# A change to a kernel

A Trainium2 kernel in Tile. Each change is traced through the code before it is run; then its result is given, and at the end why.

## The inputs

From the reference program:

~~~python
D_MODEL = 1024
BATCH = 1
SEQ = 512
DEPTH = 1
D_MIX = D_MODEL
CONV_W = D_MIX // 4
LRU_W = (D_MIX - CONV_W) // 2
GLA_V = D_MIX - CONV_W - LRU_W
CONV_K = 31
LRU_CONV_K = 4
LRU_BLOCKS = 6
LRU_BW = LRU_W // LRU_BLOCKS
LRU_C = 8.0
GLA_HEADS = 4
GLA_DV = GLA_V // GLA_HEADS
GLA_DK = GLA_DV // 2
GLA_RANK = 16
GLA_TAU = 16.0
GLA_CHUNK = 64
IN_WIDTH = 2 * CONV_W + 2 * LRU_W + 2 * GLA_HEADS * GLA_DK + GLA_V + GLA_RANK + GLA_V
N_GROUPS = 4
EXPERTS_PER_GROUP = 4
TOP_K = 2
D_EXPERT = D_MODEL // 2
EPS = 1e-6
DEPTH_2 = 2
GRID_W = 64
NA_HEADS = 8
NA_HEAD_DIM = 64
NA_WIN_ROWS = 8
NA_WIN_COLS = 16
NA_QCOL_BLOCK = NA_WIN_COLS
NA_KCOL_BLOCK = 2 * NA_WIN_COLS
SW_HEADS = 8
SW_KV_HEADS = 2
SW_HEAD_DIM = 64
SW_WINDOW = 128
SW_BLOCK = 128
REL_BUCKETS = 32
REL_MAX_DIST = 128
D_FF = 2816
N_BRANCHES = 2
NEG = -1e30
NA_WIDTH = NA_HEADS * NA_HEAD_DIM
SW_Q_WIDTH = SW_HEADS * SW_HEAD_DIM
SW_KV_WIDTH = SW_KV_HEADS * SW_HEAD_DIM
_drawn_inputs = setup_inputs
def setup_inputs(seed=0):
    out = dict(first_inputs(seed))
    for name, value in second_inputs(seed + 1).items():
        if name != "x":
            out[name + "_2"] = value
    return out
def setup_inputs(seed=0):
    import zlib
    import numpy as np
    out = dict(_drawn_inputs(seed))
    spreads = {}
    factors = {'g_mix': 6.214,
     'conv_dw_b': 7.455,
     'conv_ln_g': 8.0,
     'conv_ln_b': 8.0,
     'lru_conv_b': 6.082,
     'lru_b_a': 8.0,
     'lru_b_i': 8.0,
     'gla_b_gate': 8.0,
     'gla_norm_g': 8.0,
     'g_ffn': 5.124,
     'b_route_group': 8.0,
     'b_route_expert': 8.0,
     'mix_norm_2': 4.49,
     'b_gate_2': 8.0,
     'na_q_norm_2': 8.0,
     'na_k_norm_2': 8.0,
     'na_rpb_2': 5.418,
     'sw_q_norm_2': 8.0,
     'sw_k_norm_2': 8.0,
     'sw_sink_2': 8.0,
     't5_rel_table_2': 8.0}
    for name, (base, spread) in spreads.items():
        noise = np.random.default_rng([zlib.crc32(name.encode()), seed]).standard_normal(out[name].shape)
        drawn = base * np.exp(spread * noise) if base else spread * noise
        out[name] = __import__('jax').numpy.asarray(drawn.astype(out[name].dtype))
    for name, factor in factors.items():
        out[name] = (out[name] * factor).astype(out[name].dtype)
    return out
~~~

## The kernel

This version passes the check below. Parts that the changes do not touch are left out, as marked.

~~~python
import itertools
import math
from contextlib import ExitStack
import numpy as np
import concourse.bacc as bacc
import concourse.bass as bass
import concourse.tile as tile
from concourse import mybir
from concourse.bass_utils import run_bass_kernel_spmd
F32 = mybir.dt.float32
F32R = mybir.dt.float32r
I32 = mybir.dt.int32
AF = mybir.ActivationFunctionType
OP = mybir.AluOpType
AX = mybir.AxisListType
PSUM = bass.MemoryType.PSUM
DRAM = bass.MemoryType.DRAM
EPS = 1e-6
NEG = -1e30
P = 128
S = 512
D = 1024
KT = D // P
MT, MR, MB = 19, 3, 8
ORDER = "c0 q1 v l0 q0 r1 c1 r2 r2 r1 g r0 w l2 l1 r0 k w o"
NL = 2
FF = 22
FH = 11
def _ap(a, off, dims):
    return bass.AP(tensor=a.tensor, offset=a.offset + off, ap=[list(d) for d in dims])
class K:
    def __init__(self, ctx, tc, A):
        self.tc, self.nc, self.A = tc, tc.nc, A
        pool = lambda name, bufs, **kw: ctx.enter_context(tc.tile_pool(name=name, bufs=bufs, **kw))
        self.cpool = pool("const", 1)
        self.xpool = pool("x", 1)
        self.wpool = pool("w", 1)
        self.spool = pool("small", 4)
        self.pspool = pool("ps", 1, space=PSUM)
        self.dpool = pool("dram", 1, space=DRAM)
        self.n = 0
        nc = self.nc
        self.ident = self.const([P, P], "ident")
        nc.gpsimd.memset(self.ident, 0.0)
        nc.gpsimd.affine_select(self.ident, self.ident, pattern=[[1, P]], compare_op=OP.not_equal,
                                fill=1.0, base=0, channel_multiplier=-1)
        self.ones_d = self.const([P, 1], "ones_d")
        nc.vector.memset(self.ones_d, 1.0 / D)
        self.ones = self.const([P, P], "ones")
        nc.gpsimd.memset(self.ones, 1.0)
        self.head_ones = self.const([P, 2], "head_ones")
        nc.vector.memset(self.head_ones, 0.0)
        for i in range(2):
            nc.vector.memset(self.head_ones[64 * i:64 * i + 64, i:i + 1], 1.0 / 64)
    def nm(self, s):
        self.n += 1
# ... lines 57 to 59 left out
    def phase(self, ctx, name, tiles, raws=0):
        self.tpool = ctx.enter_context(self.tc.tile_pool(name=name, bufs=1, reuse_waits="tile"))
        self.tbufs, self.raws, self.nraw = tiles, raws, 0
        return self.tpool
    def t(self, dt=F32, name="t"):
        return self.tpool.tile([P, 512], dt, name=self.nm(name), tag="t", bufs=self.tbufs)
    def after(self, *ins):
        ctx = ExitStack()
        for i in ins:
            ctx.enter_context(self.tc.issue_after(i.ins))
        return ctx
    def xt(self, dt=F32):
        return self.xpool.tile([P, 512], dt, name=self.nm("x"), tag="x", bufs=13)
# ... lines 73 to 75 left out
    live = {}
    def free(self, tag, n=1):
        self.live[tag] -= n
    def ps(self, tag, held=False):
        if held:
            self.live[tag] = self.live.get(tag, 0) + 1
        return self.pspool.tile([P, 512], F32, name=self.nm(tag), tag=tag, bufs=self.PS[tag])
    def weights(self, src, width=2048):
        return self.convert(self.raw(src, width), width)
    def convert(self, raw, width=2048, parts=2):
# ... lines 86 to 88 left out
        for n in range(parts):
            c = slice(n * width // parts, (n + 1) * width // parts)
            nc.scalar.copy(hi[:, c], raw[:, c])
            nc.vector.tensor_tensor(lo[:, c], raw[:, c], hi[:, c].bitcast(F32), op=OP.subtract)
        return hi, lo
    def raw(self, src, width=2048):
        n = self.nraw % (3 + self.raws)
        self.nraw += 1
        pool, bufs = (self.wpool, 3) if n < 3 else (self.tpool, self.raws)
        raw = pool.tile([P, 2048], F32, name=self.nm("raw"), tag="raw", bufs=bufs)
        self.nc.sync.dma_start(raw[:, :width], src)
        return raw
    def mm3(self, out, lhs, rhs, first, last):
        mm = self.nc.tensor.matmul
        mm(out, lhsT=lhs[0], rhs=rhs[0], start=first, stop=False)
        mm(out, lhsT=lhs[0], rhs=rhs[1], start=False, stop=False)
        mm(out, lhsT=lhs[1], rhs=rhs[0], start=False, stop=last)
# ... lines 106 to 133 left out
class Interleave:
# ... lines 135 to 151 left out
    def run(self):
        k = self.k
        ok = lambda c: c[1] is None or k.live.get(c[1][0], 0) + c[1][1] <= k.PS[c[1][0]]
        while self.chains or self.fills:
# ... lines 156 to 159 left out
            elif self.fills:
                try:
                    cost = next(self.fills[0])
                except StopIteration:
                    self.fills.pop(0)
# ... lines 165 to 175 left out
def block2(k, x, l, out=None, first=None):
    nc, A = k.nc, k.A
# ... lines 178 to 194 left out
    def spread(y):
        ps = k.ps("pt")
# ... lines 197 to 200 left out
        nc.scalar.copy(r, ps)
        return r
    def first_scale(squares):
# ... lines 204 to 212 left out
        ps = k.ps("pt")
        for j, a in enumerate((squares[-1], gained)):
# ... lines 215 to 224 left out
        ps = k.ps("pt")
# ... lines 226 to 230 left out
    def ffn(pre, final, first=None):
# ... lines 232 to 243 left out
        else:
            hi, lo, ssum = norm_operands(k.g2[pre][:, l])
# ... lines 246 to 248 left out
        def evacuate(pg, pu, hid):
# ... lines 250 to 255 left out
            nc.scalar.copy(h, u)
            nc.vector.tensor_tensor(o, u, h.bitcast(F32), op=OP.subtract)
            hid.append((h, o))
        for half in range(2):
            hid = []
            for f in range(half * FH, (half + 1) * FH):
                whi, wlo = ready.pop(0) if ready else k.weights(gu[l, f])
                pg, pu = (k.ps("o"), k.ps("o")) if f == 2 else (k.ps("mm"), k.ps("s"))
                for i in range(KT):
# ... lines 265 to 277 left out
                    if (f, i) == (2, 0):
                        r = next(rs)
                        while todo:
                            evacuate(*todo.pop(0), hid)
# ... lines 282 to 287 left out
                if first and f == 2:
                    r1 = next(rs)
                if first and 2 < f < 3 + KT:
                    d = f - 3
                    y = k.xt()
                    nc.vector.scalar_tensor_tensor(y, x[d], first.v["g_final"][:, d:d + 1], r1, op0=OP.mult, op1=OP.mult)
                    x[d] = y
            for d in range(KT):
                whi, wlo = k.weights(dn[l, half, d], FH * P)
                ps = k.ps("mm")
# ... lines 298 to 300 left out
                y = k.xt()
# ... lines 302 to 332 left out
    def softmax_tail(p, lo, hi, nmx, sm, col):
        nc.scalar.activation(p[:, lo:hi], p[:, lo:hi], AF.Exp, bias=nmx[:, col:col + 1],
                             accum_out=sm[:, col:col + 1])
    def na_bias(h):
        raw = k.tpool.tile([P, 272], F32, name=k.nm("braw"), tag="braw", bufs=2)
        nc.gpsimd.dma_start(raw, k.na_src[l * 8 + h].rearrange("j r c n -> (j r c) n"))
        b = k.tpool.tile([P, 3, 4, 8, 8], F32, name=k.nm("bna"), tag="bna", bufs=2)
        for ty, off, order in ((0, 16, ((0, 4, 0),)), (1, 8, ((0, 1, 3), (1, 4, 0))), (2, 0, ((0, 4, 0),))):
            src = raw[:, off:off + 256].rearrange("p (r s c) -> p s r c", r=8, s=4)
# ... lines 342 to 346 left out
    def transposed(grp, evac):
        pt = k.ps("pt", True)
        for a, src in enumerate(grp):
# ... lines 350 to 352 left out
        (nc.scalar.copy if evac else nc.vector.tensor_copy)(pT[:, :w], pt[:, :w])
        k.free("pt")
        return pT
    def na_head(h, q, kk, vt, b, po, done):
# ... lines 357 to 359 left out
        for pair in range(2):
# ... lines 361 to 363 left out
            for c2 in range(2):
# ... lines 365 to 370 left out
                else:
                    g1, g2 = (4, 1) if cb == 1 else (6, 3)
                    nc.tensor.matmul(ps[:, o:o + 64], lhsT=lhs, rhs=kk[half, 64 * g1:64 * g1 + 64],
                                     start=True, stop=True)
                    nc.tensor.matmul(ps[:, o + 64:o + 256], lhsT=lhs, rhs=kk[half, 64 * g2:64 * g2 + 192],
# ... lines 376 to 410 left out
    def split(ps, view=None):
        h, o = k.t(F32R, "oh"), k.t(F32R, "ol")
        if view is None:
            nc.scalar.copy(h, ps)
            nc.vector.tensor_tensor(o, ps, h.bitcast(F32), op=OP.subtract)
        else:
            src = nat(ps)
            nc.scalar.copy(per(h), src)
            nc.vector.tensor_tensor(per(o), src, per(h.bitcast(F32)), op=OP.subtract)
        return h, o
    def sw_head(hq, q, kk, vt, po, done):
# ... lines 422 to 444 left out
        nc.scalar.activation(sk, mx, AF.Exp, bias=sink)
# ... lines 446 to 453 left out
        for c0 in range(0, len(chunks), 4):
            grp = chunks[c0:c0 + 4]
            yield "pt", 1
            pT = transposed([pp[n][:, P * j:P * j + P] for n, _, j, _ in grp], c0 != 4)
            yield 0.5, 0.9
            for a, (n, kb, j, nj) in enumerate(grp):
# ... lines 460 to 463 left out
    def mix():
        hi, lo, ssum = norm_operands(k.g2["mix"][:, l])
# ... lines 466 to 472 left out
            ps = k.ps("mm", True)
# ... lines 474 to 491 left out
        def na_ready(i):
            if ("q", i) in st and ("k", i) in st:
                bias = [na_bias(h) for h in (2 * i, 2 * i + 1)]
                il.chain(heads(i, None, None, None, ona, na_head,
                               [(h, st["q", i], st["k", i], vt, b) for h, b in zip((2 * i, 2 * i + 1), bias)], None))
# ... lines 497 to 510 left out
        def values(vn):
# ... lines 512 to 517 left out
            nc.scalar.copy(vs, pt)
# ... lines 519 to 522 left out
        def fill():
# ... lines 524 to 526 left out
                ps = k.ps("mm", True)
# ... lines 528 to 555 left out
            for n in range(2, 17):
# ... lines 557 to 559 left out
                for j in range(2):
# ... lines 561 to 576 left out
                    else:
# ... lines 578 to 580 left out
                        nc.scalar.activation(g, g, AF.Tanh, scale=0.5, bias=k.hbgate[:, l * 16 + i:l * 16 + i + 1])
# ... lines 582 to 594 left out
            ps = k.ps("mm", True)
# ... lines 596 to 602 left out
        for d in range(KT):
# ... lines 604 to 611 left out
            nc.scalar.copy(h, m)
            nc.vector.tensor_tensor(o, m, h.bitcast(F32), op=OP.subtract)
            mg.append((h, o))
        for d in range(KT):
            if d % 2 == 0:
                blk = k.weights(A["wout2"][l, d // 2])
            ps = k.ps("mm")
# ... lines 619 to 621 left out
            y = k.xt()
# ... lines 623 to 625 left out
    mix()
    ffn("ffn2", out is not None)
def block2_consts(k, first):
    nc, A = k.nc, k.A
    k.g2 = {}
    for n in ("ffn1", "mix", "ffn2"):
        k.g2[n] = k.const([P, 2, KT], "g2" + n)
        nc.sync.dma_start(k.g2[n], A["g2_" + n])
    gf = first.v["g_final"]
    k.final_g2 = k.const([P, KT], "final_g2")
    nc.vector.tensor_tensor(k.final_g2, gf, k.g2["ffn1"][:, 0], op=OP.mult)
# ... lines 637 to 645 left out
    nc.sync.dma_start(k.sink, _ap(A["sink"], 0, [[0, P], [1, 16]]))
# ... lines 647 to 654 left out
    nc.sync.dma_start(oh[:32], A["t5_onehot"])
    msk = k.t(name="t5mask")
    nc.sync.dma_start(msk[:8], _ap(A["sw_mask"], 0, [[0, 8], [1, 512]]))
    ps = k.ps("pt")
    nc.tensor.matmul(ps[:8], lhsT=tab, rhs=oh[:32], start=True, stop=True)
    vec = k.t(name="t5vec")
    nc.vector.tensor_tensor(vec[:8], ps[:8], msk[:8], op=OP.add)
    line = k.dpool.tile([8, 512], F32, name="sw_vec", tag="sw_vec")
    nc.sync.dma_start(line, vec[:8])
    k.sw_src = k.dpool.tile([8, P, 384], F32, name="sw_src", tag="sw_src")
    nc.sync.dma_start(k.sw_src, _ap(line, 127, [[512, 8], [-1, P], [1, 384]]))
def na_windows(k):
    k.na_src = k.dpool.tile([16, 2, 8, 8, 272], F32, name="na_src", tag="na_src")
    for j in range(2):
        for c in range(8):
            k.nc.gpsimd.dma_start(k.na_src[:, j, :, c, :],
                                  _ap(k.A["na_rpb"], 255 - 8 * j - c, [[544, 16], [-32, 8], [1, 272]]))
class Block1:
    def __init__(self, k, ctx):
        self.k, self.nc, self.A = k, k.nc, k.A
        nc = self.nc
        self.vec = k.const([P, VEC_W], "vec")
        nc.scalar.dma_start(self.vec, self.A["vec"])
        self.v = {n: self.vec[:, a:a + w] for n, (a, w) in VEC.items()}
    def row(self, off, n):
        t = self.k.t(name="row")
        self.nc.gpsimd.dma_start(t[:, :n], _ap(self.A["rows"], off, [[0, P], [1, n]]))
        return t
    def mix(self):
        k, nc, A, v = self.k, self.nc, self.A, self.v
        with ExitStack() as ctx:
            self._mix(k.phase(ctx, "mix", 41))
            with self.k.tc.manual_schedule(engines={mybir.EngineType.PE}):
                self.out_project()
                self.route()
    def _mix(self, pool):
        k, nc, A, v = self.k, self.nc, self.A, self.v
        il = Interleave(k)
        self.x = x = [[None, None] for _ in range(4)]
        for h in range(2):
            for t in range(4):
                x[t][h] = k.xt()
                nc.sync.dma_start(x[t][h], A["x"][P * t:P * t + P, 512 * h:512 * h + 512])
        self.moe_consts()
        wa, wi, wm = k.t(name="wa"), k.t(name="wi"), k.t(name="wm")
        nc.scalar.dma_start(wa[:, :384], A["mats"][:, 0:384])
        nc.scalar.dma_start(wi[:, :384], A["mats"][:, 384:768])
        nc.scalar.dma_start(wm[:, :416], A["mats"][:, 768:1184])
        self.wroute = wm[:, 256:416].rearrange("p (k n) -> p k n", n=20)
        cact = k.const([P, KT], "cact")
        nc.scalar.activation(cact, v["c"], AF.Silu)
        ss = k.small([P, 8], "ss", bufs=2)
        for t in range(4):
            for h in range(2):
                j = k.t(name="sq")
                nc.scalar.activation(j, x[t][h], AF.Square, accum_out=ss[:, 2 * t + h:2 * t + h + 1])
        s4 = k.small([P, 4], "s4")
        nc.vector.tensor_tensor(s4, ss[:, 0:8:2], ss[:, 1:8:2], op=OP.add)
        r = k.inv_sqrt(s4, 4, "rs", scale=1.0 / D)
        xT = []
        xn = []
        for t in range(4):
            xn.append([])
# ... lines 718 to 721 left out
        for i in range(KT):
# ... lines 723 to 726 left out
            nc.scalar.copy(o, pt)
            xT.append(o)
        acc = [k.t(name="acc") for _ in range(4)]
        for i in range(KT):
            if i < 3:
                raw = k.raw(A["ada0"][i])
            else:
                raw = k.wpool.tile([P, 2048], F32R, name=k.nm("ada"), tag=("hi", "lo")[i % 2], bufs=3).bitcast(F32)
                nc.sync.dma_start(raw, A["ada0"][i])
            for q in range(4):
                src = raw[:, 512 * q:512 * q + 512]
# ... lines 738 to 743 left out
        for j in (*range(8, 16), *range(8)):
            nc.tensor.matmul(pm[:, j:j + 1], lhsT=acc[j // 4][:, P * (j % 4):P * (j % 4) + P], rhs=k.ones[:, 0:1],
# ... lines 746 to 748 left out
        nc.scalar.copy(mod[:, 0:8], pm[:, 0:8])
        hi, lo = [], []
        for i in range(KT):
            g, b = mod[:, 8 + i:9 + i], mod[:, i:i + 1]
            h, o = k.t(F32R, "xh"), k.t(F32R, "xl")
            last_a = nc.scalar.activation(h, xT[i], AF.Identity, scale=g, bias=b)
# ... lines 755 to 773 left out
        def taps(x, w, n, bias):
            u = k.t(name="u")
            nc.vector.tensor_scalar(u, x, w[:, n - 1:n], bias, op0=OP.mult, op1=OP.add)
# ... lines 777 to 789 left out
        def conv_norm():
# ... lines 791 to 817 left out
            for i in range(2):
                nc.vector.tensor_tensor(us[i], us[i], ps, op=OP.mult)
                th, z = k.t(name="th"), k.t(name="z")
                nc.scalar.activation(th, us[i], AF.Tanh, scale=lnh[:, i:i + 1], bias=lnh[:, 2 + i:3 + i])
# ... lines 822 to 845 left out
        def lru_x(i, ps):
            x3 = k.t(name="x3")
            nc.scalar.copy(x3, ps)
# ... lines 849 to 851 left out
        def lru_y(i, ps):
            y, w, th = k.t(name="y"), k.t(name="w"), k.t(name="th")
            nc.scalar.activation(w, ps, AF.Square)
            nc.scalar.copy(y, ps)
# ... lines 856 to 861 left out
        def lru(i, xc):
# ... lines 863 to 868 left out
            ra, gi, th, a = (k.t(name="lr") for _ in range(4))
            nc.scalar.activation(ra, pa, AF.Sigmoid, bias=v["lru_b"][:, i:i + 1])
            nc.scalar.activation(gi, pi, AF.Sigmoid, bias=v["lru_b"][:, 3 + i:4 + i])
# ... lines 872 to 901 left out
        nc.gpsimd.dma_start(norm_g[:, :384], _ap(A["rows"], ROW_NORM_G, [[0, P], [1, 384]]))
        def gla_in(key, ps):
            t = k.t(name="qk")
            nc.scalar.copy(t, ps)
# ... lines 906 to 916 left out
        def gla():
# ... lines 918 to 930 left out
            for p in range(2):
                y, n = kd[p]
                nc.scalar.activation(n, n, AF.Ln, bias=1.0)
# ... lines 934 to 953 left out
            for h in range(4):
                p, hh = divmod(h, 2)
                rows = slice(64 * hh, 64 * hh + 64)
                yield "s", 1
                ps = k.ps("s", True)
                for t in range(4):
                    c = slice(P * t, P * t + P)
                    nc.tensor.matmul(ps[:, c], lhsT=ki[p][rows, c], rhs=qi[p][rows, c], start=True, stop=True)
# ... lines 962 to 972 left out
            for p in range(2):
# ... lines 974 to 978 left out
                (nc.scalar.copy if p else nc.vector.tensor_copy)(o, pt)
# ... lines 980 to 985 left out
            for p in range(2):
                yield "s", 2
                kv = [k.ps("s", True) for _ in range(2)]
                for t in range(4):
                    for par in range(2):
                        pr = slice(64 * par, 64 * par + 64)
                        for hh in range(2):
                            rows = slice(64 * hh, 64 * hh + 64)
                            h = 2 * p + hh
                            nc.tensor.matmul(kv[par][rows, 96 * t:96 * t + 96],
# ... lines 996 to 998 left out
                for c in range(7):
                    for hh in range(2):
                        rows = slice(64 * hh, 64 * hh + 64)
                        e = slice(96 * hh, 96 * hh + 96)
                        src = kv[c % 2][rows, 96 * (c // 2):96 * (c // 2) + 96]
                        if c == 0:
                            nc.vector.tensor_copy(st[rows, 0, e], src)
                        else:
                            nc.vector.scalar_tensor_tensor(st[rows, c, e], st[rows, c - 1, e], dec[p][rows, c:c + 1],
# ... lines 1008 to 1013 left out
            for t in range(4):
# ... lines 1015 to 1027 left out
                nc.scalar.copy(o[:, :384], po[:, :384])
# ... lines 1029 to 1054 left out
            ps = k.ps("mm", True)
# ... lines 1056 to 1061 left out
            ps = k.ps("mm", True)
# ... lines 1063 to 1077 left out
        def qk_in(i):
            with k.after(last_a, last_v):
                blk = k.weights(W[2 + i])
            for j, n in enumerate("qk"):
                gla_in((n, i), fm(blk, j))
                yield 5.2
        def v_in():
            blks = [k.weights(WT[i], 1536) for i in range(2)]
            for t in range(4):
                ps = tm(blks, t)
                o = k.t(name="vt")
                nc.scalar.copy(o[:, :384], ps[:, :384])
                k.free("mm")
                vt.append(o)
                yield 3.9
        def lru_in(b):
            blk = k.weights(W[4 + b])
            for j in range(2):
                n = 2 * b + j
                (lru_y if n > 2 else lru_x)(n % 3, fm(blk, j))
                yield 5.2
        def gates():
            blks = [k.weights(WT[i], 1536) for i in range(2, 4)]
            for t in range(4):
                out_gate(t, tm(blks, t))
                yield 3.9
        with k.after(last_p):
            na_windows(k)
        def consts():
            block2_consts(k, self)
            yield 0
        self.rows, self.cact = {}, cact
        parts = {"c0": conv(0), "c1": conv(1), "q0": qk_in(0), "q1": qk_in(1), "v": v_in(), "l0": lru_in(0),
                 "l1": lru_in(1), "l2": lru_in(2), "g": gates(), "k": consts(), "w": self.router(), "o": self.out_first(mixed)}
        for i, n in enumerate(("gt1", "sh2", "g2")):
            parts[f"r{i}"] = self.ada_row(n)
        step = lambda g: (yield next(g))
        for n in ORDER.split():
            il.fill(parts[n] if ORDER.split().count(n) == 1 else step(parts[n]))
        il.run()
        self.mixed = mixed
    def ada_sum(self, ps, raw, kt, stop=True):
        self.nc.tensor.matmul(ps, lhsT=self.cact[:, kt:kt + 1].to_broadcast([P, P]), rhs=raw, start=kt == 0,
                              stop=stop and kt == KT - 1)
    def ada_row(self, name):
        k, nc, A = self.k, self.nc, self.A
        s = ("gt1", "sh2", "g2").index(name)
        self.rows[name] = []
        for h in range(2):
            b = self.row((2 * s + h) * 512, 512)
            ps = k.ps("mm", True)
            for q in range(2):
                raw = k.raw(A["ada1"][2 * s + h, q])
                for i in range(4):
                    self.ada_sum(ps, raw[:, 512 * i:512 * i + 512], 4 * q + i)
            o = k.t(name="mrow")
            nc.vector.tensor_tensor(o, ps, b, op=OP.add)
            k.free("mm")
            if name == "g2":
                g = self.row(ROW_G_FFN + 512 * h, 512)
                nc.vector.scalar_tensor_tensor(o, o, 1.0, g, op0=OP.add, op1=OP.mult)
            self.rows[name].append(o)
            yield 7.0
    def gt2_row(self):
        k, nc, A = self.k, self.nc, self.A
        self.gt2 = [k.ps("s") for _ in range(2)]
        def load(n):
            raws = [k.t(name="ada") for _ in range(4)]
            for i, raw in enumerate(raws):
                nc.sync.dma_start(raw, A["ada1"][6 + n // 2, n % 2][:, 512 * i:512 * i + 512])
            return raws
        bias = k.t(name="bias"), k.t(name="bias")
        for h in range(2):
            nc.sync.dma_start(bias[h][0:1], _ap(A["rows"], (6 + h) * 512, [[1, 1], [1, 512]]))
        raws = [load(0), load(1)]
        yield
        for n in range(4):
            for i, raw in enumerate(raws.pop(0)):
                self.ada_sum(self.gt2[n // 2], raw, 4 * (n % 2) + i, False)
                if i == 3 and n < 2:
                    raws.append(load(n + 2))
                yield
            if n % 2:
                nc.tensor.matmul(self.gt2[n // 2], lhsT=k.ones[0:1, :], rhs=bias[n // 2][0:1], start=False, stop=True)
                yield
    def router(self):
        k, nc = self.k, self.nc
        line = k.dpool.tile([2, D], F32, name="row2", tag="row2")
        for j, n in enumerate(("g2", "sh2")):
            for h in range(2):
                nc.gpsimd.dma_start(line[j:j + 1, 512 * h:512 * h + 512], self.rows[n][h][0:1])
        cols = k.small([P, 2, KT], "cols", bufs=1)
        nc.gpsimd.dma_start(cols, _ap(line, 0, [[1, P], [D, 2], [P, KT]]))
        w, u = (k.t(name="wr2")[:, :160].rearrange("p (k n) -> p k n", n=20) for _ in range(2))
        wide = lambda j: cols[:, j, :, None].to_broadcast([P, KT, 20])
        nc.vector.tensor_tensor(u, self.wroute, wide(1), op=OP.mult)
        nc.vector.tensor_tensor(w, self.wroute, wide(0), op=OP.mult)
        shift = k.small([P, 20], "shift", bufs=1)
        nc.vector.tensor_reduce(shift, u.rearrange("p k n -> p n k"), axis=AX.X, op=OP.add)
        self.wroute = w
        yield 0
        ps = k.ps("o", True)
        nc.tensor.matmul(ps[:, :20], lhsT=k.ones, rhs=shift, start=True, stop=True)
        nc.vector.tensor_tensor(self.brow, self.brow, ps[:, :20], op=OP.add)
        k.free("o")
        yield 0.2
    def out_first(self, mixed):
        k = self.k
        self.out_blks = [k.weights(self.A["wout"][0, q]) for q in range(2)]
        self.out_ps = [k.ps("mm", True) for _ in range(2)]
        todo = list(range(KT))
        while todo:
            i = next((i for i in todo if mixed[i]), None)
            if i is None:
                yield None
                continue
            todo.remove(i)
            for t, ps in enumerate(self.out_ps):
                self.out_mm(ps, mixed[i], i, t, len(todo) == KT - 1, not todo)
            yield 1.3
        k.free("mm", 2)
    def out_mm(self, ps, z, i, t, first, last):
        tk, c = slice(P * t, P * t + P), slice((i % 4) * 512, (i % 4 + 1) * 512)
        self.k.mm3(ps, [a[:, tk] for a in z], [a[:, c] for a in self.out_blks[i // 4]], first, last)
    def out_project(self):
        k, nc, A, x, mixed, rows = self.k, self.nc, self.A, self.x, self.mixed, self.rows
        v = nc.vector
        ss = k.small([P, 8], "ss", bufs=2)
        self.hrows = k.dpool.tile([S, D], F32, name="moe_h", tag="moe_h")
        self.lg = k.small([P, 4, 20], "lg", bufs=1)
        part = k.small([P, 4, 20], "lgpart", bufs=1)
        pl = k.ps("o")
        self.spare = self.gt2_row()
        def turned(t, h):
            pt = k.ps("pt")
            for i in range(4):
                nc.tensor.transpose(pt[:, P * i:P * i + P], x[t][h][:, P * i:P * i + P], k.ident)
            xT = k.t(name="hT")
            nc.scalar.copy(xT, pt)
            return xT
        def logits(t, h, xT):
            ps = pl[:, 80 * h + 20 * t:80 * h + 20 * t + 20]
            for i in range(4):
                nc.tensor.matmul(ps, lhsT=xT[:, P * i:P * i + P], rhs=self.wroute[:, 4 * h + i, :], start=i == 0,
                                 stop=i == 3)
            return ps
        def norm(t):
            s1 = k.small([P, 1], "s1")
            v.tensor_tensor(s1, ss[:, 2 * t:2 * t + 1], ss[:, 2 * t + 1:2 * t + 2], op=OP.add)
            return k.inv_sqrt(s1, 1, "r1", scale=1.0 / D)
        def store(t, h, z):
            nc.gpsimd.dma_start(self.hrows[P * t:P * t + P, 512 * h:512 * h + 512], z)
        todo, xT = [], []
        for n in range(9):
            h, t = divmod(n, 4)
            if n < 2:
                ps = self.out_ps[n]
            elif n < 8:
                if t == 0:
                    self.out_blks = [k.weights(A["wout"][h, q]) for q in range(2)]
                ps = k.ps("mm")
            for i in range(KT):
                if 1 < n < 8:
                    self.out_mm(ps, mixed[i], i, t, i == 0, i == KT - 1)
                elif n == 8 and i < 3:
                    next(self.spare)
                if n == 2 and i in (2, 4) or n > 2 and i == (2 if n < 8 else 1):
                    xT.append(turned(*todo[len(xT)]))
                if n == 2 and i in (5, 7) or n > 2 and i == (5 if n < 8 else 2):
                    prev = todo.pop(0)
                    pr = logits(*prev, xT.pop(0))
# ... lines 1249 to 1255 left out
            v.tensor_tensor(m, ps, rows["gt1"][h], op=OP.mult)
# ... lines 1257 to 1259 left out
            if n == 4:
                next(self.spare)
            if n == 5:
                self.ahead = [k.raw(A["moe"][0, b]) for b in range(3)]
            if h:
                r = norm(t)
                z = [k.t(name="h2") for _ in range(2)]
                for j in range(2):
                    if t < 3:
                        v.scalar_tensor_tensor(z[j], x[t][j], r, rows["g2"][j], op0=OP.mult, op1=OP.mult)
                        nc.gpsimd.tensor_tensor(z[j], z[j], rows["sh2"][j], op=OP.add)
# ... lines 1271 to 1273 left out
        def last(j):
            for n, op in (("g2", OP.mult), ("sh2", OP.add)):
                (nc.gpsimd, v)[j].tensor_tensor(z[j], z[j], rows[n][j], op=op)
            store(3, j, z[j])
        self.last_rows = last
    def route(self):
        k, nc, A = self.k, self.nc, self.A
        v, lg = nc.vector, self.lg
        c1 = lambda n: k.small([P, 4], n, bufs=1)
        c16 = lambda n: k.small([P, 4, 4, 4], n, bufs=1)
        def spare(n):
            for _ in range(n):
                next(self.spare)
        sets = lg.rearrange("p t (g e) -> p (t g) e", e=4)
        one, other = (sets[:, :, None, :] if j else sets[:, :, :, None] for j in range(2))
        one, other = (a.to_broadcast([P, 20, 4, 4]) for a in (one, other))
        above, same = (k.t(name="set")[:, :320].rearrange("p (s a b) -> p s a b", a=4, b=4) for _ in range(2))
        place = k.small([P, 4, 5, 4], "place", bufs=1)
        v.tensor_tensor(same, other, one, op=OP.is_equal)
        v.tensor_tensor(above, other, one, op=OP.is_gt)
        v.tensor_tensor(same, same, self.earlier[:, None, :, :].to_broadcast([P, 20, 4, 4]), op=OP.mult)
        v.tensor_tensor(above, above, same, op=OP.add)
        v.tensor_reduce(place.rearrange("p t g e -> p (t g) e"), above, axis=AX.X, op=OP.add)
        goh = k.small([P, 4, 4], "goh", bufs=1)
        v.tensor_scalar(goh, place[:, :, 0, :], 0.0, None, op0=OP.is_equal)
        eo = k.small([P, 2, 4, 16], "eo", bufs=1)
        groups = lambda a: a.rearrange("p t (g e) -> p t g e", g=4)
        for j in range(2):
            v.scalar_tensor_tensor(groups(eo[:, j]), place[:, :, 1:5, :], float(j),
                                   goh[:, :, :, None].to_broadcast([P, 4, 4, 4]), op0=OP.is_equal, op1=OP.mult)
        an = k.small([P, 4, 16], "any", bufs=1)
        prefix = k.small([P, 5, 16], "prefix", bufs=1)
        v.memset(prefix[:, 0], 0.0)
        v.tensor_tensor(an, eo[:, 0], eo[:, 1], op=OP.add)
        v.tensor_copy(prefix[:, 1], an[:, 0])
        for t in range(1, 4):
            v.tensor_tensor(prefix[:, t + 1], prefix[:, t], an[:, t], op=OP.add)
        spare(5)
        pr = k.ps("o")
        nc.tensor.matmul(pr[:, :80], lhsT=k.ones, rhs=prefix.rearrange("p t e -> p (t e)"), start=True, stop=False)
        nc.tensor.matmul(pr[:, :64], lhsT=self.before, rhs=an.rearrange("p t e -> p (t e)"), start=False, stop=True)
        self.last_rows(0)
        self.last_rows(1)
        self.teo = k.small([P, 2, 4, 16], "teo", F32R, bufs=1)
        tmp = k.small([P, 2, 4, 16], "rtmp", bufs=1)
        c8 = lambda n: k.small([P, 8], n, bufs=1)
        j8 = lambda a: a.rearrange("p (j t) -> p j t", j=2)
        both = lambda a: a[:, None].to_broadcast([P, 2, 4, 16])
        self.rank, self.ebase, self.w = c8("rank"), c8("ebase8"), c8("w8")
        ranks = pr[:, :64].rearrange("p (t e) -> p t e", e=16)
        v.tensor_tensor(self.teo, eo, self.tok[:, None, :, None].to_broadcast([P, 2, 4, 16]), op=OP.mult)
        v.tensor_tensor(tmp, eo, both(ranks), op=OP.mult)
        v.tensor_reduce(j8(self.rank), tmp, axis=AX.X, op=OP.add)
        spare(1)
        self.index = self.tokens_of(self.rank)
        for _ in self.spare:
            pass
        mx = k.small([P, 1], "mx1", bufs=1)
        v.tensor_reduce(mx, pr[:, 64:80], axis=AX.X, op=OP.max)
        self.most = k.small([P, 1], "most", I32, bufs=1)
        v.tensor_copy(self.most, mx)
        first = self.first[:, None, :].to_broadcast([P, 4, 16])
        v.tensor_tensor(tmp, eo, both(first), op=OP.mult)
        v.tensor_reduce(j8(self.ebase), tmp, axis=AX.X, op=OP.add)
        m = c8("m12")
        v.tensor_tensor(tmp, eo, both(lg[:, :, 4:20]), op=OP.mult)
        v.tensor_reduce(j8(m), tmp, axis=AX.X, op=OP.add)
        gl = lg[:, :, 0:4]
        gm, ge, psel = c1("gm"), k.small([P, 4, 4], "ge", bufs=1), c1("psel")
# ... lines 1343 to 1360 left out
    def tokens_of(self, rank):
        k, nc = self.k, self.nc
        ps = k.ps("o")
# ... lines 1364 to 1370 left out
        idx = k.small([P, 16], "index", I32, bufs=4)
        nc.vector.tensor_copy(idx, ps[:, :16])
        return idx
    def gather(self, idx):
        k, nc = self.k, self.nc
        rows = k.tpool.tile([P, D], F32, name=k.nm("xg"), tag="rows", bufs=MB)
        nc.gpsimd.indirect_dma_start(out=rows, out_offset=None, in_=self.hrows,
                                     in_offset=bass.IndirectOffsetOnAxis(ap=idx, axis=0))
        return rows
    def turn(self, rows):
        k, nc = self.k, self.nc
        xe = []
        for g in range(2):
            pt = k.ps("pt")
            for i in range(4):
                nc.tensor.transpose(pt[:, P * i:P * i + P], rows[:, 512 * g + P * i:512 * g + P * i + P], k.ident)
            h, o = k.t(F32R, "xh"), k.t(F32R, "xl")
            nc.scalar.copy(h, pt)
# ... lines 1389 to 1393 left out
        pg, pu = k.ps("mm"), k.ps("s")
# ... lines 1395 to 1403 left out
    def down(self, g, weights, tags=("o", "o")):
# ... lines 1405 to 1409 left out
        nc.scalar.copy(h, pt)
# ... lines 1411 to 1416 left out
                k.mm3(po[q], (h[:, fs], o[:, fs]), weights(), f == 0, f == 3)
            if f == 1:
                yield
        yield po
    def rows_of(self, po):
        y = self.k.tpool.tile([P, D], F32, name=self.k.nm("y"), tag="rows", bufs=MB)
        for q in range(2):
            self.nc.vector.tensor_tensor(y[:, 512 * q:512 * q + 512], po[q], self.rows["gt2"][q], op=OP.mult)
        return y
    def moe(self):
        with ExitStack() as ctx:
            self.k.phase(ctx, "moe", MT, MR)
            self._moe()
    def moe_consts(self):
        k, nc = self.k, self.nc
        self.before = k.const([P, P], "before")
        nc.gpsimd.affine_select(self.before, k.ones, pattern=[[1, P]], compare_op=OP.is_gt, fill=0.0, base=0,
                                channel_multiplier=-1)
        self.slots = k.const([P, P], "slots")
        nc.gpsimd.iota(self.slots, pattern=[[1, P]], base=0, channel_multiplier=0, allow_small_or_imprecise_dtypes=True)
        self.first = k.const([P, 16], "first")
        nc.gpsimd.iota(self.first, pattern=[[P, 16]], base=0, channel_multiplier=0, allow_small_or_imprecise_dtypes=True)
        self.tok = k.const([P, 4], "tok")
        nc.gpsimd.iota(self.tok, pattern=[[P, 4]], base=0, channel_multiplier=1, allow_small_or_imprecise_dtypes=True)
        self.earlier = k.const([P, 4, 4], "earlier")
        nc.gpsimd.affine_select(self.earlier, k.ones[:, :16].rearrange("p (a b) -> p a b", a=4), pattern=[[1, 4], [-1, 4]],
                                compare_op=OP.is_gt, fill=0.0, base=0, channel_multiplier=0)
        self.brow = k.const([P, 20], "brow")
        nc.gpsimd.dma_start(self.brow, _ap(self.A["rows"], ROW_ROUTE, [[0, P], [1, 20]]))
    def _moe(self):
        k, nc, W = self.k, self.nc, self.A["moe"]
        self.rows["gt2"] = []
        for h in range(2):
            o = k.t(name="gt2")
            nc.scalar.copy(o, self.gt2[h])
            self.rows["gt2"].append(o)
        order = []
        for e in range(17):
            order += [(e, b) for b in range(4) if e < 16] + [(e - 1, b) for b in (4, 5) if e]
        raws, ready = self.ahead, []
        k.nraw = len(raws)
        todo = iter(order[len(raws):])
        def load(n):
            raws.extend(k.raw(W[b]) for b in itertools.islice(todo, n))
        def convert():
            ready.append(k.convert(raws.pop(0), parts=2))
            load(1)
        def stream():
            for n in range(len(order)):
                while len(ready) < 3 and raws:
                    convert()
                w = ready.pop(0)
                for j in range(4):
                    yield [a[:, 512 * j:512 * j + 512] for a in w]
        weights = stream().__next__
        self.y = k.dpool.tile([16 - NL, P, D], F32, name="moe_y", tag="moe_y")
        load(MR)
        convert()
        self.more()
        rows = {e: self.gather(self.index[:, e:e + 1]) for e in range(2)}
        xe, g = {0: self.turn(rows.pop(0))}, {}
        self.late, self.xT = [], []
        add = self.combine(self.rank, NL)
        def store(e, po):
            nc.gpsimd.dma_start(self.y[e], self.rows_of(po))
        for e in range(14):
            rows[e + 2] = self.gather(self.index[:, e + 2:e + 3])
            g[e] = self.gate_up(xe.pop(e), weights)
            if e < NL:
                self.late_slots(e)
            xe[e + 1] = self.turn(rows.pop(e + 1))
            if e:
                *_, po = self.down(g.pop(e - 1), weights)
                store(e - 1, po)
        self.manual = ExitStack()
        E = mybir.EngineType
        self.manual.enter_context(k.tc.manual_schedule(engines={E.PE, E.DVE, E.Activation}))
        g[14] = self.gate_up(xe.pop(14), weights)
        xe[15] = self.turn(rows.pop(15))
        d13, d14 = self.down(g.pop(13), weights), self.down(g.pop(14), weights)
        next(d13)
        next(d13)
        store(13, next(d13))
        next(d14)
        next(add)
        g[15] = self.gate_up(xe.pop(15), weights)
        d15 = self.down(g.pop(15), weights, ("mm", "s"))
        next(d14)
        next(d15)
# ... lines 1506 to 1508 left out
        for _ in add:
# ... lines 1510 to 1528 left out
    def late_rows(self, n, po):
        k, nc = self.k, self.nc
        for q in range(2):
            y, h, o = k.t(name="y"), k.t(F32R, "late"), k.t(F32R, "late")
            nc.vector.scalar_tensor_tensor(y, po[q], self.late[n][1], self.rows["gt2"][q], op0=OP.mult, op1=OP.mult)
            nc.scalar.copy(h, y)
            nc.vector.tensor_tensor(o, y, h.bitcast(F32), op=OP.subtract)
            self.late[n].append((h, o))
    def residual(self, po):
        k, nc = self.k, self.nc
        banks = []
        def late(i, n):
            c = slice(P * (i % 4), P * (i % 4) + P)
            for j, a in enumerate(self.late[n][2 + i // 4]):
                nc.tensor.matmul(banks[i], lhsT=a[:, c], rhs=self.late[n][0], start=False, stop=n == NL - 1 and j == 1,
                                 skip_group_check=True)
        def start(tiles):
            for _ in tiles:
# ... lines 1547 to 1556 left out
        for i in range(KT):
# ... lines 1558 to 1560 left out
            o = k.xt()
            (nc.scalar.copy if i % 2 else nc.vector.tensor_copy)(self.grouped(o), self.natural(banks[i]))
            self.xT.append(o)
    def combine(self, rank, late=0):
# ... lines 1565 to 1567 left out
        slot, w, i, sloti = c8("slot"), c8("wk"), c8("in"), c8("sloti", I32)
        v.tensor_scalar(slot, rank, 0.0, float(P - 1), op0=OP.max, op1=OP.min)
        v.tensor_tensor(i, slot, rank, op=OP.is_equal)
# ... lines 1571 to 1573 left out
        v.tensor_tensor(slot, slot, self.ebase, op=OP.add)
        v.tensor_tensor(slot, slot, i, op=OP.mult)
        v.tensor_copy(sloti, slot)
        y = self.y.rearrange("e p d -> (e p) d")
        def fetch(t):
            both = []
            for j in range(2):
                b = k.tpool.tile([P, D], F32, name=k.nm("yg"), tag="rows", bufs=MB)
# ... lines 1582 to 1585 left out
        def add(t, both):
            for h in range(2):
                xt = self.x[t][h]
                c = slice(512 * h, 512 * h + 512)
                for j in range(2):
                    wt = w[:, 4 * j + t:4 * j + t + 1]
                    if h==0 and t<2:
                        nc.scalar.mul(both[j][:, c], both[j][:, c], wt)
                        nc.gpsimd.tensor_tensor(xt, xt, both[j][:, c], op=OP.add)
                    else:
                        v.scalar_tensor_tensor(xt, both[j][:, c], wt, xt, op0=OP.mult, op1=OP.add)
# ... lines 1597 to 1599 left out
        for t in range(4):
            add(t, got.pop(0))
# ... lines 1602 to 1605 left out
    def more(self):
        k, nc, A, tc = self.k, self.nc, self.A, self.k.tc
        tab = k.dpool.tile([P, 16], I32, name="index", tag="index")
        more_y = k.dpool.tile([16, P, D], F32, name="more_y", tag="more_y")
        most = nc.values_load(self.most[0:1, 0:1], min_val=0, max_val=S)
        W = A["moe"]
        def weights(e):
            for b in range(6):
                for j in range(4):
                    raw, hi, lo = k.t(name="mraw"), k.t(F32R, "mhi"), k.t(F32R, "mlo")
                    nc.sync.dma_start(raw, W[bass.ds(e, 1), b].rearrange("o p n -> (o p) n")[:, 512 * j:512 * j + 512])
                    nc.scalar.copy(hi, raw)
                    nc.vector.tensor_tensor(lo, raw, hi.bitcast(F32), op=OP.subtract)
                    yield hi, lo
        with tc.If(most > P):
            first, self.y = self.y, more_y
            for b in range(1, 4):
                rank = k.small([P, 8], "rankb", bufs=1)
                nc.vector.tensor_scalar(rank, self.rank, float(-P * b), None, op0=OP.add)
                nc.gpsimd.dma_start(tab, self.tokens_of(rank))
                with tc.For_i(0, 16, 1) as e:
                    idx = k.small([P, 1], "idx1", I32, bufs=1)
                    nc.gpsimd.dma_start(idx, tab[:, bass.ds(e, 1)])
                    w = weights(e)
                    nxt = lambda: next(w)
                    *_, y = self.down(self.gate_up(self.turn(self.gather(idx)), nxt), nxt)
                    y = self.rows_of(y)
                    nc.gpsimd.dma_start(more_y[bass.ds(e, 1)].rearrange("o p n -> (o p) n"), y)
                for _ in self.combine(rank):
                    pass
            self.y = first
# ... lines 1637 to 1656 left out
def pack1(a):
# ... lines 1658 to 1661 left out
    o["ada1"] = np.ascontiguousarray(w[:, 2048:].reshape(2, 4, P, 8, 512).transpose(3, 0, 2, 1, 4)).reshape(8, 2, P, 2048)
# ... lines 1663 to 1666 left out
    slot = lambda c0, h, g: np.concatenate([c0 + 48 * h + ar(48), g])
# ... lines 1668 to 1677 left out
    for c0 in (1664, 2064):
        x = _tiles(w, c0 + ar(384))
# ... lines 1680 to 1697 left out
    o["rows"] = np.concatenate([a["b_ada"][0, 2048:], a["g_ffn"][0], a["gla_norm_g"][0], a["b_route_group"][0],
# ... lines 1699 to 1705 left out
def pack2(a):
# ... lines 1707 to 1716 left out
    for l in range(L):
# ... lines 1718 to 1721 left out
        pair = lambda c0, c1: np.stack([_tiles(w, c0), _tiles(w, c1)], 1)
# ... lines 1723 to 1729 left out
        blocks.append(np.stack([b.reshape(P, 2048) for b in bl]))
# ... lines 1731 to 1736 left out
    for n in ("ffn1", "mix", "ffn2"):
# ... lines 1738 to 1749 left out
    for ty, (cb, ks, order) in enumerate(((0, 0, (0, 1, 2, 3)), (1, 8, (3, 0, 1, 2)), (3, 32, (0, 1, 2, 3)))):
        col = 16 * cb + qc
        st = np.clip(col - 8, 0, 48)
        for s, g in enumerate(order):
# ... lines 1754 to 1765 left out
def build(tc, A, out):
    with ExitStack() as ctx:
        k = K(ctx, tc, A)
        b = Block1(k, ctx)
        b.mix()
        b.moe()
        k.phase(ctx, "block2", 41)
# ... lines 1773 to 1775 left out
def kernel(**inputs):
# ... lines 1777 to 1779 left out
    A = {n: nc.dram_tensor(f"in_{n}_dram", v.shape, mybir.dt.from_np(v.dtype), kind="ExternalInput").ap()
# ... lines 1781 to 1787 left out
~~~

## The check

Each version is built for the chip and then run in the instruction-level simulator with its race detector on. The run must end, and the outputs must be finite and agree with the reference within bounds. A version can fail by a data race, a semaphore race, a deadlock, NaN or inf, wrong values, a read of memory that it has not written, or a refusal by the build. The simulator fills memory that was never written with NaN and refuses most reads of bytes that still belong to an earlier tile. Tile gives a tile its slot at its first write; tiles of one tag take their slots in the order in which the code first writes them, while other ready work may be reordered; a deadlock over slots is found when the kernel is built.

## Change 1, to the kernel above

~~~diff
--- before.py
+++ after.py
@@ -683,7 +683,7 @@
     def mix(self):
         k, nc, A, v = self.k, self.nc, self.A, self.v
         with ExitStack() as ctx:
-            self._mix(k.phase(ctx, "mix", 41))
+            self._mix(k.phase(ctx, "mix", 31))
             with self.k.tc.manual_schedule(engines={mybir.EngineType.PE}):
                 self.out_project()
                 self.route()
~~~

### Trace

1. The diff has one hunk. In `Block1.mix`, `self._mix(k.phase(ctx, "mix", 41))` becomes `... 31`. It changes `self.tbufs`, the slot count of tag "t" in the pool "mix", so ten [P,512] tiles of 2 KiB go: 20 KiB per partition less. No shape, semaphore, PSUM tag or index changes. The "moe" and "block2" phases keep their own counts.

2. Space: the pool shrinks, so no fit question arises. The open question is whether the tiles that must be live together exceed 31. `t()` passes `tag="t", bufs=self.tbufs`, so every `k.t` tile in `_mix`, `ada_row`, `router`, `out_project` and `route` draws from these slots.

3. Early part of `_mix`. `wa, wi, wm` are 3 tiles. The eight "sq" tiles are read by nothing later and go at once. `xn` and `xT` hold up to 8 each, if `xn` uses this tag (its lines are left out). That is 19. Then `acc` adds 4 to 3 + 8, which is 15. All fit in 31.

4. The hi/lo loop: for each i, `h, o = k.t(F32R, "xh"), k.t(F32R, "xl")`. First trip: 3 + 8 xT + 2 = 13, plus perhaps 4 acc. Last trip: 3 + 16 + 1 xT = 20. Fits. These 16 are the normalised activations. The bodies of `fm` and `tm` are left out, but the projections take only a weight block and a column index, so `hi` and `lo` are their other operand and stay live until the last projection.

5. The order of the fills is `c0 q1 v l0 q0 r1 c1 r2 r2 r1 g r0 w l2 l1 r0 k w o`. The last projection is `l1`, after `l2`. Question: what is live while `l2` (lru_in(2), n = 4 and 5, so `lru_y(1)` and `lru_y(2)`) is evacuated?

6. Counted at the evacuation of n = 5, from printed lines:
 - hi/lo: 16, since l1 still has to read them.
 - `wa`, `wi`: 2, LRU matrices by their names; LRU block 2 has its x only from l1 (n = 2), so they are still needed.
 - `wroute`: 1, either `wm` or the `wr2` tile that replaces it.
 - rows: sh2 two, g2 two, gt1 one, each `o = k.t(name="mrow")` kept in `self.rows`. gt1 and the rest are read in `out_project`: 5.
 - LRU x for n = 0 and 1: at least 2, as x3 or a successor; their gates y come with n = 3 (in l1) and n = 4.
 - `lru_y(1)`: at least 1, and `lru_y(2)` asks for `y, w, th`: 3.
 The sum is 30 before conv and GLA.

7. Conv and GLA by then: c0 and c1 are issued, and both must survive until `out_project`, which reads `mixed[i]` for n = 2 to 7. A `mixed` entry is a pair, as `[a[:, tk] for a in z]` fed to `mm3` shows. Finished conv means 2 × 2 = 4 tiles; finished GLA means 3 × 2 = 6. Unfinished GLA holds even more: four q/k tiles ("qk" or successors), four `vt`, and out_gate results for four t. The lines that allocate `mixed` are left out, but in the least case conv carries two chunks of data and GLA several, so at least 4 more. The lower bound is about 34, the likely figure 38 to 40, close under the old 41.

8. Could reuse rescue this? A slot is freed only when all accessors of its tile are done. The 16 hi/lo tiles wait for the l1 matmuls. Could those run early, since the PE needs only PSUM for them? The n = 2 and n = 3 matmuls each need an "mm" bank, and `lru_y`'s evacuation of n = 5 (`nc.scalar.activation(w, ps, AF.Square)`, `nc.scalar.copy(y, ps)`) holds one until it gets slots. The rows and `mixed` wait for `out_project`, which comes after every fill.

9. Tiles of one tag get slots in code order, so no later tile can pass the stuck one. `xt` cannot absorb the load: it has 13 slots, 8 held by `x`. The size of PS["mm"] is left out. After hi/lo go, the load would be 6 rows + 16 mixed + 1 = 23, which fits, so the jam lies before that point.

10. Other places: `out_project` and `route` under the PE manual schedule add hT, h2, "set" and spare loads (two sets of four plus two bias) to that 23. That is tight against 31 as well: 23 + 8 + 2 = 33 if both sets load while all of `mixed` is still live. This is a second pressure point of the same kind.

11. Weighing: no new access, race or illegal operand exists; fewer slots only add waits. The need before l1 finishes exceeds 31 by several tiles whose releases lie later in program order, on every schedule that keeps first-write order. The forecast is a slot deadlock, found at build; the remaining doubt lies in the unprinted conv, GLA and `mixed` allocations.

Verdict before the run: it deadlocks (chance of passing: 5 in 100).

### Result

The version deadlocked.

~~~text
DeadlockException: Deadlock detected!
Tile raw173_1067 (needed by I-1068, InstDMACopy from kernel.py::99) is waiting for a slot of tag 'raw' of pool 'w' (bufs=3); all of that tag's slots are held by raw140_868, raw141_874, raw172_1061.
Tile lr123_769 (needed by I-773, InstActivation from kernel.py::873) is waiting for a slot of tag 't' of pool 'mix' (bufs=31); all of that tag's slots are held by lr121_767, lr122_768, normg81_393, qk93_538, qk95_565, u115_726, u118_758, u88_473, vt103_608, vt105_635, vt107_662, vt109_689, wa9_118, wi10_119, wm11_120, xh62_305, xh64_310, xh66_315, xh68_320, xh70_325, xh72_330, xh74_335, xh76_340, xl63_306, xl65_311, xl67_316, xl69_321, xl71_326, xl73_331, xl75_336, xl77_341.
Tile mm139_867 (needed by I-870, InstMatmult from kernel.py::1120) is waiting for a slot of tag 'mm' of pool 'ps' (bufs=2); all of that tag's slots are held by mm128_791, mm136_838.
If the tiles on a line above must be live at the same time, raise bufs= for their tag or give some of them another tag.
  line 1783, in kernel: with tile.TileContext(nc) as tc:
~~~

## Why change 1 failed

Another version passed the same check. Against the failing version (the hunks that bear on the fault; 8 others are left out):

~~~diff
--- before.py
+++ after.py
@@ -683,7 +683,7 @@
     def mix(self):
         k, nc, A, v = self.k, self.nc, self.A, self.v
         with ExitStack() as ctx:
-            self._mix(k.phase(ctx, "mix", 31))
+            self._mix(k.phase(ctx, "mix", 41))
             with self.k.tc.manual_schedule(engines={mybir.EngineType.PE}):
                 self.out_project()
                 self.route()
~~~

The cause is `k.phase(ctx, "mix", 31)`: every `k.t` tile of `_mix` draws on 31 slots. The message's holders add up to 31: 8 xh, 8 xl, wa, wi, wm, four vt, two qk, three u, normg, two lr.

`lru` asks for four lr tiles (`ra, gi, th, a`). Two got slots; lr123, needed by I-773, gets none. The 16 xh/xl tiles are released only after the later projections. Those need "mm" banks, and mm128 and mm136 hold both. Likely these belong to the q0 projection, whose evacuation `t = k.t(name="qk")` stands behind lr123 in first-write order. I-870, likely the matmul in `ada_sum`, waits for mm139, so raw140 and raw141, likely the loads of that row, stay held. raw172 was first written much later, likely for another row, and raw173 waits too. The circle is closed.

The deciding rule is that tiles of one tag take slots in code order, as the check's text says, and that a slot returns only when its tile's accessors are done.

The hunk restoring `k.phase(ctx, "mix", 41)` removes the shortage and so cures it. The same lines were protected in the passing kernel by the ten extra slots.

On a chip. The build stops while the instructions are being ordered, so no program exists and nothing reaches a chip.

The trace in hindsight. Step 8 decided it: hi/lo tiles cannot leave, because later projections need "mm" banks whose evacuation needs "t" slots; step 9 added the code-order rule. Recounted, step 6's terms 16 + 2 + 1 + 5 + 2 + 1 + 3 give 30, and step 7's least 4 more give 34. That place was never reached: the build jammed earlier, at the first `lru`, with no mrow among the 31 holders. The result settles that step 9's unprinted "mm" depth is 2 and that normg, four vt and two qk were live. Step 3's `xn`, step 6's reading of `wa`, `wi` by name, and step 7's figure of 38 to 40 rested on left-out lines or a guess. Step 10's second pressure point was not run at 31; the passing version has 41 slots there.

To carry over. When a change cuts the `bufs` of a shared tag, count the long-lived tiles at each early consumer too, then check whether their release needs a bank whose evacuation waits for that same tag.
